# A change to a kernel

A Trainium2 kernel in Tile for eight cores. Each change is traced through the code before it is run; then its result is given, and at the end why.

## The inputs

From the reference program:

~~~python
D_MODEL = 1024
BATCH = 1
SEQ = 512
DEPTH = 2
GRID_W = 64
CTX_LEN = 256
HEAD_DIM = 64
MIX_W = D_MODEL
POOL_W = MIX_W // 4
POOL_WINDOWS = (2, 4, 8, 16)
POOL_GW = POOL_W // len(POOL_WINDOWS)
ATT_W = MIX_W // 2
ATT_HEADS = ATT_W // HEAD_DIM
ATT_KV_HEADS = max(1, ATT_HEADS // 4)
ATT_GROUP = ATT_HEADS // ATT_KV_HEADS
ATT_KV_W = ATT_KV_HEADS * HEAD_DIM
WINDOW = 128
ATT_BLOCK = 128
HG_VW = MIX_W - POOL_W - ATT_W
HG_HEADS = HG_VW // HEAD_DIM
HG_DK = HEAD_DIM
HG_DV = HEAD_DIM
HG_KW = HG_HEADS * HG_DK
HG_CHUNK = 64
IN_SIZES = (POOL_W, ATT_W, ATT_KV_W, ATT_KV_W, HG_KW, HG_KW, HG_KW, HG_VW, HG_VW)
IN_W = sum(IN_SIZES)
D_FF = 4 * D_MODEL
ROPE_BASE = 10000.0
EPS = 1e-6
NEG_BIG = -1e30
kernel_name = "hybrid_pool_swa_hgrn2_prefix_dit"
_drawn_inputs = setup_float32
def setup_float32(seed: int = 0) -> dict:
    key = jax.random.key(0)
    ks = jax.random.split(key, 20)
    nrm = lambda k, shape, s: jax.random.normal(k, shape, jnp.float32) * s
    return {
        'x': nrm(ks[0], (BATCH, SEQ, D_MODEL), 1.0),
        'c': nrm(ks[1], (BATCH, D_MODEL), 1.0),
        'ctx': nrm(ks[2], (BATCH, CTX_LEN, D_MODEL), 1.0),
        'c_ctx': nrm(ks[3], (D_MODEL,), 1.0),
        'w_ada': nrm(ks[4], (DEPTH, D_MODEL, 6 * D_MODEL), D_MODEL ** -0.5),
        'b_ada': nrm(ks[5], (DEPTH, 6 * D_MODEL), 0.02),
        'norm1_w': 1.0 + nrm(ks[6], (DEPTH, D_MODEL), 0.1),
        'w_in': nrm(ks[7], (DEPTH, D_MODEL, IN_W), D_MODEL ** -0.5),
        'pool_w': nrm(ks[8], (DEPTH, len(POOL_WINDOWS), POOL_GW, POOL_GW), POOL_GW ** -0.5),
        'pool_scale': 1.0 + nrm(ks[9], (DEPTH, POOL_W), 0.1),
        'attn_sink': nrm(ks[10], (DEPTH, ATT_HEADS), 0.5),
        'hg_lower': nrm(ks[11], (DEPTH, 2, HG_KW), 0.5),
        'hg_norm_w': 1.0 + nrm(ks[12], (DEPTH, HG_DV), 0.1),
        'w_out': nrm(ks[13], (DEPTH, MIX_W, D_MODEL), MIX_W ** -0.5),
        'norm2_w': 1.0 + nrm(ks[14], (DEPTH, D_MODEL), 0.1),
        'w_mlp1': nrm(ks[15], (DEPTH, D_MODEL, D_FF), D_MODEL ** -0.5),
        'w_mlp2': nrm(ks[16], (DEPTH, D_FF, D_MODEL), D_FF ** -0.5),
        'final_norm_w': 1.0 + nrm(ks[17], (D_MODEL,), 0.1),
    }
def setup_float32(seed=0):
    import zlib
    import numpy as np
    out = dict(_drawn_inputs(seed))
    spreads = {}
    factors = {'attn_sink': 8.0, 'hg_lower': 8.0}
    for name, (base, spread) in spreads.items():
        noise = np.random.default_rng([zlib.crc32(name.encode()), seed]).standard_normal(out[name].shape)
        drawn = base * np.exp(spread * noise) if base else spread * noise
        out[name] = __import__('jax').numpy.asarray(drawn.astype(out[name].dtype))
    for name, factor in factors.items():
        out[name] = (out[name] * factor).astype(out[name].dtype)
    return out
def setup_inputs():
    return {k: jnp.asarray(v).astype(jnp.bfloat16) for k, v in setup_float32(0).items()}
~~~

## The kernel

This version passes the check below. Parts that the changes do not touch are left out, as marked.

~~~python
from concourse import mybir, bass
import numpy as np
import ml_dtypes
AF = mybir.ActivationFunctionType
ALU = mybir.AluOpType
AX = mybir.AxisListType
BF = mybir.dt.bfloat16
F32 = mybir.dt.float32
U16 = mybir.dt.uint16
G8 = [list(range(8))]
ALL = ("core_a", "core_b", "hbm")
EPS = 1e-6
CH = 32
BIG = 1e36
def input_shard_spec():
    return {
        "x": (None, ALL, None),
        "ctx": (None, ALL, None),
        "w_ada": (None, None, ALL),
        "b_ada": (None, ALL),
        "w_mlp1": (None, None, ALL),
        "w_mlp2": (None, ALL, None),
        "attn_sink": (None, ALL),
        "hg_lower": (None, None, ("core_a", "core_b")),
        "pool_scale": (None, ALL),
    }
# ... lines 27 to 78 left out
def _mask_consts():
    s = np.arange(128)[:, None]
    t = np.arange(128)[None, :]
    same = s // CH == t // CH
    return np.stack([same & (s <= t), same & (s >= t)], 1).astype(np.uint16).reshape(128, 256)
# ... lines 84 to 99 left out
def kernel(tc, ins, outs):
# ... lines 101 to 104 left out
    class Seq:
        def __init__(self, eng, key):
            self.eng, self.key = eng, key
        def __getattr__(self, name):
            f = getattr(self.eng, name)
            def call(*a, **k):
                r = f(*a, **k)
                if track["on"]:
                    prev = track.get(self.key)
                    if prev is not None:
                        tc.add_manual_dep(r.ins, prev.ins.name, mybir.DependencyInfo(mybir.DependencyClass.NoSync, mybir.DependencyReason.SCHED_ONLY), reason="order")
                    track[self.key] = r
                return r
            return call
    act, dve, pe = Seq(nc.scalar, "act"), Seq(nc.vector, "dve"), Seq(nc.tensor, "pe")
    act.preload_act_table_set("natural_log_exp_and_others")
    with tc.sbuf_pool(name="sb", bufs=1) as sb, tc.psum_pool(name="ps", bufs=1) as ps:
        cnt = [0]
        inlayer = [None]
        def T(shape, dt=BF, name="t", tag=None, bufs=None):
            cnt[0] += 1
            if tag is None:
                if inlayer[0] is None:
                    tag = "%s_%d" % (name, cnt[0])
                else:
                    base = name if name != "t" else "%s_%s_%s" % (name, "x".join(map(str, shape)), "f" if dt == F32 else "b")
                    n = inlayer[0].get(base, 0)
                    inlayer[0][base] = n + 1
                    tag = "%s_%d" % (base, n)
            return sb.tile(shape, dt, name=tag if inlayer[0] is None else "%s_%d" % (name, cnt[0]), tag=tag, bufs=bufs)
        def P1():
            return ps.tile([128, 512], F32, name="p1", tag="p1", bufs=2)
        def PT1():
            return ps.tile([128, 512], F32, name="pt", tag="pt", bufs=1)
        def PJ():
            return ps.tile([128, 512], F32, name="pj", tag="pj", bufs=2)
        def P2():
            return ps.tile([128, 1024], F32, name="p2", tag="p2", bufs=1)
        junk = ps.tile([128, 512], F32, name="junk", tag="junk", bufs=1)
        def dep(a, b):
            tc.add_manual_dep(a.ins, b.ins.name, mybir.DependencyInfo(mybir.DependencyClass.Sync, mybir.DependencyReason.DATA), reason="paced")
        def fill(n):
            for _ in range(n):
                pe.matmul(junk[:], lhsT=ident, rhs=cb[:, 0:512], start=True, stop=True)
        def warm(n, after, src=None):
            if track["on"]:
                return
            with tc.high_priority(offset=-3000):
                for _ in range(n):
                    r = cb[:, 0:512] if src is None else src
                    m = pe.matmul(junk[:, 0:r.shape[1]], lhsT=ident, rhs=r, start=True, stop=True)
                    dep(m, after)
        gate_inst = [None]
        def ld(out, in_):
            i = nc.sync.dma_start(out=out, in_=in_)
            if gate_inst[0] is not None:
                dep(i, gate_inst[0])
        wada0 = T([128, 8, 768], name="wada", tag="wada")
        def ld_wada(w, l, j):
            ld(w[:, :, j * 256:(j + 1) * 256], ins["w_ada"][l, :, j * 256:(j + 1) * 256].rearrange("(k p) c -> p k c", p=128))
# ... lines 165 to 179 left out
        def C(n):
            return cb[:, off[n][0]:off[n][0] + off[n][1]]
# ... lines 182 to 186 left out
        VT = T([128, 44], F32)
        def load_ada1():
            w = T([128, 8, 768], name="wada", tag="wada")
            for j in range(3):
                ld_wada(w, 1, j)
            wada.append(w)
        Wqk, Wn, Wg, Wo, W1, W2 = [], [], [], [], [], []
        sinkT, plw, vecs_in = [], [], []
        def col(l, o, n):
            return ins["w_in"][l][:, bass.ds(o, n)].rearrange("(k p) c -> p k c", p=128)
        def load_qk(l):
            a = T([128, 8, 128], name="wqk", tag="wqk")
            ld(a[:, :, 0:64], col(l, pid * 64 + 256, 64))
            ld(a[:, :, 64:128], col(l, (pid // 4) * 64 + 768, 64))
            Wqk.append(a)
        def load_in(l):
            wi = ins["w_in"][l]
            if l == 1:
                load_qk(l)
            b = T([128, 8, 352], name="wn", tag="wn")
            for i, (o, n) in enumerate(((1024, 64), (1280, 64), (1536, 64))):
                ld(b[:, :, i * 64:(i + 1) * 64], col(l, (pid // 2) * 64 + o, 64))
            ld(b[:, :, 192:224], col(l, pid * 32 + 1792, 32))
            ld(b[:, :, 224:288], col(l, (pid // 4) * 64 + 896, 64))
            ld(b[:, :, 288:352], col(l, (pid // 2) * 64, 64))
            Wn.append(b)
# ... lines 213 to 230 left out
        def prep(l, after):
            sc, h = vecs_in[l]
            f = sinkT[l][0]
            dep(dve.tensor_copy(f[0:32, 2:3], sc[:]), after)
            dep(dve.tensor_copy(f[:, 3:4], h[:]), after)
        def load_out(l):
            o = T([128, 8, 1024], name="wo", tag="wo")
            wo = ins["w_out"][l]
            ld(o[0:64], wo[256:768, :].rearrange("(r p) c -> p r c", p=64))
            ld(o[64:96], wo[768:1024, :].rearrange("(r p) c -> p r c", p=32))
            ld(o[96:128], wo[0:256, :].rearrange("(r p) c -> p r c", p=32))
            Wo.append(o)
        def load_mlp(l):
            a = T([128, 8, 512], name="w1", tag="w1")
            ld(a[:], ins["w_mlp1"][l].rearrange("(k p) c -> p k c", p=128))
            b = T([128, 4, 1024], name="w2", tag="w2")
            ld(b[:], ins["w_mlp2"][l].rearrange("(k p) c -> p k c", p=128))
            W1.append(a), W2.append(b)
# ... lines 249 to 255 left out
        def load_consts():
            ld(cb[:], cb_d[:, :])
            ld(cf[:], cf_d[:, :])
            ld(mk[:].rearrange("p a b -> p (a b)"), mk_d[:, :])
            ld(bd[:].rearrange("p a b -> p (a b)"), bd_d[bass.ds(pid // 2, 1), :, :].rearrange("g p f -> (g p) f"))
            ld(hl[:].rearrange("p a b c -> p (a b c)"), ins["hg_lower"][:, :, :].rearrange("a b c -> (a b c)")[None, :].to_broadcast([128, 256]))
        load_qk(0)
        ld_wada(wada0, 0, 2)
        AT = T([128, 2, 6, 128], name="AT")
# ... lines 265 to 273 left out
        with tc.collective(replica_groups=G8, shared_outs=shared, sems=28) as cc:
            sems = list(cc.sems)
            def bcast(dst, src, **kw):
                s = sems.pop()
                inc = cc.remote_dma_broadcast_einops(dst, src, remote_sem=s, **kw)
                return lambda: cc.wait_inc(s, inc, acquire=[dst])
            def AG(dst, src):
                return bcast(dst, src, repeat="R p f -> S p R f")
            def AGT2(dst, src):
                ws = [bcast(dst[:, 4 * i:4 * i + 4].rearrange("p k (r t) -> p k r t", r=8), src[:, 4 * i:4 * i + 4], repeat="R p k t -> S p k R t") for i in range(2)]
                return lambda: [w() for w in ws]
            def AGT(dst, src):
                return bcast(dst[:].rearrange("p k (r t) -> p k r t", r=8), src[:], repeat="R p k t -> S p k R t")
            def sigm(r, z, tmp):
                act.activation(tmp, z, AF.Exp, scale=-1.0)
                act.activation(tmp, tmp, AF.Ln, bias=1.0)
                act.activation(r, tmp, AF.Exp, scale=-1.0)
# ... lines 291 to 293 left out
            def silu_c():
                vp = P1()
                pe.matmul(vp[:, 0:16], lhsT=Vc[:], rhs=ident[0:16, 0:16], start=True, stop=True)
                dve.tensor_scalar(cz[:], vp[:, 0:16], -43.0, None, ALU.max)
                sigm(ct[:], cz[:], ct[:])
                dve.tensor_tensor(sil[:].rearrange("p a b -> p (a b)"), cz[:], ct[:], ALU.mult)
            def vecs():
                vp = P1()
                pe.matmul(vp[:, 0:44], lhsT=Vn[:], rhs=ident[0:44, 0:44], start=True, stop=True)
                dve.tensor_copy(VT[:], vp[:, 0:44])
            bT = [VT[:, 0:6], VT[:, 6:12]]
            nw = [[VT[:, 12 + 8 * l:20 + 8 * l], VT[:, 28 + 8 * l:36 + 8 * l]] for l in range(2)]
            def ada_mm(l, p, js, after=None):
                for j in js:
                    for k in range(8):
                        m = pe.matmul(p[:, j * 2:(j + 1) * 2], lhsT=wada[l][:, k, j * 128:(j + 1) * 128], rhs=sil[:, :, k], start=(k == 0), stop=(k == 7))
                        if after is not None:
                            dep(m, after)
            def ada(l, p=None):
                if p is None:
                    p = P1()
                    ada_mm(l, p, range(6))
                m = T([128, 6, 2], name="mT")
                r = dve.tensor_tensor(m[:], p[:, 0:12].rearrange("p (j c) -> p j c", c=2), bT[l][:, :, None].to_broadcast([128, 6, 2]), ALU.add)
                w = AG(mallT[l][:], m[:].rearrange("p j c -> p (j c)"))
                return w, r
            def ada_post(l):
                m = mallT[l][:].rearrange("p r (j c) -> p (r j) c", c=2)
                r = {}
                for i in range(2):
                    A = T([128, 8, 2], F32)
                    B = T([128, 8, 2], F32)
                    dve.scalar_tensor_tensor(A[:], m[:, (3 * i + 1) * 8:(3 * i + 2) * 8, :], 1.0, nw[l][i][:, :, None].to_broadcast([128, 8, 2]), ALU.add, ALU.mult)
                    dve.tensor_copy(B[:], m[:, 3 * i * 8:(3 * i + 1) * 8, :])
                    r["A%d" % i], r["B%d" % i] = A, B
                return r
            def ada_gate(l, r, i, after=None):
# ... lines 331 to 336 left out
                for hf in range(2):
                    p = PJ()
                    for k in range(4):
                        m = pe.matmul(p[0:96, k * 128:(k + 1) * 128], lhsT=gm[:, hf * 4 + k, :], rhs=ident, start=True, stop=True)
# ... lines 341 to 351 left out
            def diag_rstd(a, b):
                act.activation(st[a:b, 5:6], st[a:b, 4:5], AF.Ln, bias=epst[a:b])
                act.activation(st[a:b, 6:7], st[a:b, 5:6], AF.Exp, scale=-0.5)
                act.activation(dg[a:b, a:b], ident[a:b, a:b], AF.Identity, scale=st[a:b, 6:7])
            def rstd_fin(a, b, n=3):
                dve.reduce_sum(st[a:b, 4:5], st[a:b, 0:n], axis=AX.X)
                diag_rstd(a, b)
            def modL(dst, A, B):
                px, py = PJ(), PJ()
                h = T([128, 8, 64], name="hown")
                at = {0: (px, 0), 1: (px, 1), 4: (px, 2), 5: (px, 3), 2: (py, 0), 3: (py, 1), 6: (py, 2), 7: (py, 3)}
# ... lines 363 to 377 left out
            def modT(a, b, A, B, c, after=None):
                n = b - a
                p = P1() if after is None else PT1()
                h = T([128, 8, n], name="hown")
                for k in range(8):
# ... lines 383 to 395 left out
            CHK = ((0, 512), (512, 768), (768, 1024))
            def resid(p, a, b, G, last=False, chk=CHK, after=None):
                for i, (c0, c1) in enumerate(chk):
                    cs = slice(c0, c1)
                    ty = T([96, 512], F32, name="ty", tag="ty%d" % (i % 2))
                    tv = ty[a:b, 0:c1 - c0]
                    ti = dve.tensor_tensor(tv, p[i], G[a:b, cs], ALU.mult)
                    if after is not None:
                        dep(ti, after)
                    dve.tensor_tensor(xr[a:b, cs], xr[a:b, cs], tv, ALU.add)
                    if not last:
                        pool_e.tensor_copy(xn[a:b, cs], xr[a:b, cs])
                    act.activation(tv, xr[a:b, cs], AF.Square, scale=1.0 / 32, accum_out=st[a:b, i:i + 1])
            act.activation(xn[:], xb[:], AF.Square, scale=1.0 / 32, accum_out=st[:, 4:5])
            silu_c()
            diag_rstd(0, 96)
            raw_l = modT(0, 64, None, None, 0)
            wl = AGT(hTl[0], raw_l)
            vecs()
            adp = P1()
            ada_mm(0, adp, range(6))
            dve.tensor_copy(xr[:], xb[:])
            w, gate_inst[0] = ada(0, adp)
            warm(9, gate_inst[0], wada[0][:, 0, 0:512])
            load_in(0)
            load_consts()
            load_g(0)
            gate_inst[0] = None
            w()
            mods = [ada_post(0), None]
            md = mods[0]
            wl()
            def modk(x, k, c):
                if k % 3 == 2 and c == 0:
                    return act.activation(x, x, AF.Identity, scale=md["A0"][:, k, c:c + 1], bias=md["B0"][:, k, c:c + 1])
                return dve.tensor_scalar(x, x, md["A0"][:, k, c:c + 1], md["B0"][:, k, c:c + 1], ALU.mult, ALU.add)
            for k in range(8):
                mi = modk(hTl[0][:, k, :], k, 0)
                if k == 0:
                    m0 = mi
            mcs = []
            raw_c = modT(64, 96, None, None, 1, m0)
            wc = AGT(hTc[0], raw_c)
            wc()
            for k in range(8):
                mcs.append(modk(hTc[0][:, k, :], k, 1))
            own_l = T([128, 8, 64])
            own_c = T([128, 8, 32])
            for o, rw, c in ((own_l, raw_l, 0), (own_c, raw_c, 1)):
                n = 64 if c == 0 else 32
                pool_e.tensor_tensor(o[:], rw[:], md["A0"][:, :, c:c + 1].to_broadcast([128, 8, n]), ALU.mult)
                pool_e.tensor_tensor(o[:], o[:], md["B0"][:, :, c:c + 1].to_broadcast([128, 8, n]), ALU.add)
            def qk_lat(l):
                qkl = P1()
                for k in range(8):
                    mm = pe.matmul(qkl[:], lhsT=Wqk[l][:, k, :], rhs=hTl[0][:, k, :], start=(k == 0), stop=(k == 7))
                    if k == 0:
                        gate_inst[0] = mm
                sv, inlayer[0] = inlayer[0], None
                if l == 0:
                    load_out(0)
                load_mlp(l)
                if l == 0:
                    load_ada1()
                gate_inst[0] = None
                inlayer[0] = sv
                qb = T([128, 512], name="qb")
                qbi = act.copy(qb[:], qkl[:])
                rp = P1()
                pe.matmul(rp[:], lhsT=C("rot"), rhs=qb[:], start=True, stop=True)
                t1 = T([128, 512])
                t2 = T([128, 512])
                dve.tensor_tensor(t1[:], qb[:], C("cos"), ALU.mult)
                dve.tensor_tensor(t2[:], rp[:], C("sin"), ALU.mult)
                qT = T([64, 512], name="qT")
                kT = T([64, 512], name="kT")
                dve.tensor_tensor(qT[:], t1[0:64], t2[0:64], ALU.add)
                kTi = dve.tensor_tensor(kT[:], t1[64:128], t2[64:128], ALU.add)
                return qT, kT, kTi, mm
            def lower_bound(after):
                lb = T([128, 2, 64], F32, name="lb", tag="lb")
                oml = T([128, 2, 64], F32, name="oml", tag="oml")
                dep(dve.tensor_tensor(lb[:], hl[:, 1], hl[:, 0], ALU.subtract), after)
                dve.tensor_scalar(lb[:], lb[:], -43.0, None, ALU.max)
                sigm(lb[:], lb[:], oml[:])
                dve.tensor_scalar(oml[:], lb[:], -1.0, 1.0, ALU.mult, ALU.add)
                return lb, oml
            nextl = {}
            for l in range(2):
                inlayer[0] = nextl
                nextl = {}
                ctxq = l == 0
                nt = 96 if ctxq else 64
                md = mods[l]
                def gates(l=l, md=md, nt=nt, ctxq=ctxq):
                    gp = PJ()
                    for m in range(2):
                        for k in range(8):
                            pe.matmul(gp[:, m * 96:m * 96 + 64], lhsT=Wg[l][:, k, m * 128:(m + 1) * 128], rhs=own_l[:, k, :], start=(k == 0), stop=(k == 7))
                        if ctxq:
                            for k in range(8):
                                pe.matmul(gp[:, m * 96 + 64:m * 96 + 96], lhsT=Wg[l][:, k, m * 128:(m + 1) * 128], rhs=own_c[:, k, :], start=(k == 0), stop=(k == 7))
                    gz = T([128, 2, nt], F32, name="gz")
                    gr = T([128, 2, nt], F32, name="gr")
                    gs = T([128, 8, nt], name="gs")
                    dve.tensor_scalar(gz[:], gp[:, 0:192].rearrange("p (m t) -> p m t", m=2)[:, :, 0:nt], -43.0, None, ALU.max)
                    sigm(gr[:], gz[:], gr[:])
                    dve.scalar_tensor_tensor(gz[:], gz[:], sinkT[l][0][:, 3:4], gr[:], ALU.mult, ALU.mult)
                    for r in range(8):
                        q = (r % 4) * 32
                        pool_e.tensor_copy(gs[64:96, r, :], gz[q:q + 32, r // 4, :])
                    return gs
                if l == 1:
                    gs = gs_next
                HL, HC = hTl[0], hTc[0]
                qT, kT, kTi, qmm = qk_next if l == 1 else qk_lat(0)
                zc = T([128, 6, 192], F32, name="zc", tag="x8")
                nat = T([128, 6, 160], name="nat")
                def proj_tile(ti):
                    p = PJ()[:]
                    for k in range(8):
                        if ti < 2:
                            lh = HC[:, k, ti * 128:(ti + 1) * 128]
                        else:
                            lh = HL[:, k, (ti - 2) * 128:(ti - 1) * 128]
                        pe.matmul(p[:, 0:352], lhsT=lh, rhs=Wn[l][:, k, :], start=(k == 0), stop=(k == 7))
                    dve.tensor_scalar(zc[:, ti, :], p[:, 0:192], -43.0, None, ALU.max)
                    act.copy(nat[:, ti, :], p[:, 192:352])
                sg = T([128, 6, 192], F32, name="sg", tag="x4b")
                tmp = T([128, 6, 192], F32, name="tmp", tag="x4c")
                hq = T([128, 6, 64], name="hq")
                kk = T([128, 6, 128], name="kk")
                qt = T([128, 6, 2, 64], name="qt")
                kt = T([128, 6, 2, 64], name="kt")
                vb = T([128, 6, 4, 32], name="vb")
                ZT = T([128, 6, 2, 128], name="ZT")
                Hs = T([128, 48], F32, name="Hs")
                U = T([128, 32, 24], F32, name="U", tag="x2")
                if l == 1:
                    gg = T([128, 6, 128], F32, name="gg")
                    lb, oml = lbs
                gsgn = -1.0 if l == 0 else 1.0
                rslot = {0: 0, 1: 16, 2: 8}
                last_k = [None]
                def hg_group(g, mcs=()):
                    sl = slice(2 * g, 2 * g + 2)
                    nw = 2 if l == 0 or g == 0 else 0
                    act.activation(tmp[:, sl], zc[:, sl], AF.Exp, scale=-1.0)
                    act.activation(tmp[:, sl], tmp[:, sl], AF.Ln, bias=1.0)
                    act.activation(sg[:, sl], tmp[:, sl], AF.Exp, scale=-1.0)
                    pool_e.tensor_tensor(hq[:, sl], zc[:, sl, 0:64], sg[:, sl, 0:64], ALU.mult)
                    if l == 0:
                        pool_e.tensor_scalar(kk[:, sl], sg[:, sl, 64:192], -1.0, 1.0, ALU.mult, ALU.add)
                        gsrc = tmp[:, sl, 64:192]
                    else:
                        fv = sg[:, sl, 64:192]
                        bc = lambda a: a[:].rearrange("p a b -> p (a b)")[:, None, :].to_broadcast([128, 2, 128])
                        dve.tensor_tensor(fv, fv, bc(oml), ALU.mult)
                        dve.tensor_tensor(fv, fv, bc(lb), ALU.add)
                        pool_e.tensor_scalar(kk[:, sl], fv, -1.0, 1.0, ALU.mult, ALU.add)
                        act.activation(gg[:, sl], fv, AF.Ln)
                        gsrc = gg[:, sl]
                    pool_e.tensor_tensor(vb[:, sl], nat[:, sl, None, 0:32].to_broadcast([128, 2, 4, 32]), C("vmask").rearrange("p (c v) -> p c v", c=4)[:, None, :, :].to_broadcast([128, 2, 4, 32]), ALU.mult)
                    yield
                    ep = P1()
                    epv = ep[:, 0:256].rearrange("p (d t c) -> p d t c", d=2, t=2)
                    for d in range(2):
                        pe.matmul(ep[:, d * 128:(d + 1) * 128], lhsT=cf[:, d * 128:(d + 1) * 128], rhs=gsrc[:, :, d * 64:(d + 1) * 64], start=True, stop=True)
                    for i in range(2):
                        pe.matmul(ep[:, 256 + i * 8:256 + (i + 1) * 8], lhsT=gsrc[:, i, :], rhs=cf[:, 256:264], start=True, stop=True)
                    yield
                    eq = T([128, 2, 2, 64], F32, name="eq", tag="eq", bufs=2)
                    ek = T([128, 2, 2, 64], F32, name="ek", tag="ek", bufs=2)
                    act.activation(ek[:], epv.rearrange("p d t c -> p t d c"), AF.Exp, scale=-gsgn)
                    act.activation(eq[:], epv.rearrange("p d t c -> p t d c"), AF.Exp, scale=gsgn)
                    ki = dve.scalar_tensor_tensor(kt[:, sl].rearrange("p t d c -> p (t d c)"), ek[:].rearrange("p t d c -> p (t d c)"), BIG, kk[:, sl].rearrange("p t c -> p (t c)"), ALU.min, ALU.mult)
                    warm(nw, ki)
                    last_k[0] = ki
                    dv = [ki]
                    for d in range(2):
                        dv.append(dve.scalar_tensor_tensor(qt[:, sl, d, :], eq[:, :, d, :], BIG, hq[:, sl, :], ALU.min, ALU.mult))
                    rs_ = rslot[g]
                    dv.append(dve.tensor_copy(Hs[0:64, 16 * g:16 * g + 16], ep[0:64, 256:272]))
                    dve.tensor_copy(Hs[64:128, 2 * rs_:2 * rs_ + 16], ep[64:128, 256:272][:, ::-1])
                    if mcs:
                        for d in dv:
                            dep(d, mcs[7])
                    yield
                    up = P1()
                    for i in range(2):
                        pe.matmul(up[:, i * 128:(i + 1) * 128], lhsT=kt[:, 2 * g + i].rearrange("p d c -> p (d c)"), rhs=vb[:, 2 * g + i].rearrange("p c v -> p (c v)"), start=True, stop=True)
                    inner = ctxq or g > 0
                    if inner:
                        zp = PJ()
                        for i in range(2):
                            pe.matmul(zp[:, i * 256:i * 256 + 128], lhsT=qt[:, 2 * g + i].rearrange("p d c -> p (d c)"), rhs=ident, start=True, stop=True)
                            pe.matmul(zp[:, i * 256 + 128:i * 256 + 256], lhsT=kt[:, 2 * g + i].rearrange("p d c -> p (d c)"), rhs=ident, start=True, stop=True)
                    yield
                    uv = up[:, 0:256].rearrange("p (c v) -> p v c", v=32)
                    act.copy(U[0:64, :, 8 * g:8 * g + 8], uv[0:64])
                    act.copy(U[64:128, :, rs_:rs_ + 8], uv[64:128][:, :, ::-1])
                    if inner:
                        act.copy(ZT[:, sl].rearrange("p t a b -> p (t a b)"), zp[:])
                        yield
                        aps = [PJ(), PJ()]
                        for i in range(2):
                            for d in range(2):
                                r = slice(d * 64, d * 64 + 64)
                                pe.matmul(aps[d][:, i * 128:(i + 1) * 128], lhsT=ZT[r, 2 * g + i, 1, :], rhs=ZT[r, 2 * g + i, 0, :], start=True, stop=True)
                        yield
                        for d in range(2):
                            dve.copy_predicated(AT[:, d, sl], mk[:, None, d, :].to_broadcast([128, 2, 128]), aps[d][:, 0:256].rearrange("p (t s) -> p t s", t=2))
                def qk_ctx():
                    qkc = PT1()
                    for k in range(8):
                        pe.matmul(qkc[:, 0:256], lhsT=Wqk[l][:, k, :], rhs=HC[:, k, :], start=(k == 0), stop=(k == 7))
                    kcT = T([64, 256], name="kcT")
                    dve.tensor_copy(kcT[:], qkc[64:128, 0:256])
                    qcT = None
                    if ctxq:
                        qcT = T([64, 256], name="qcT")
                        dve.tensor_scalar(qcT[:], qkc[0:64, 0:256], 0.125, None, ALU.mult)
                    return kcT, qcT
                msrc = T([128, 8, nt], name="msrc")
                hm = T([128, 8], F32)
                last_av = [None]
                sinkf, sinkb = sinkT[l]
                def att(i, qsrc, blocks, dst):
                    n = len(blocks)
                    w_ = n * 128
                    sp = P2() if n > 2 else PJ()
                    for j, (ka, m, va) in enumerate(blocks):
                        o = sp[:, j * 128:(j + 1) * 128]
                        pe.matmul(o, lhsT=qsrc, rhs=ka, start=True, stop=m is None)
                        if m is not None:
                            pe.matmul(o, lhsT=ident, rhs=m, start=False, stop=True)
                    pe.matmul(sp[:, w_:w_ + 1], lhsT=C("avg"), rhs=sinkb[:], start=True, stop=True)
                    yield
                    dve.reduce_max(hm[:, i:i + 1], sp[:, 0:w_ + 1], axis=AX.X, negate=True)
                    den = T([128, 2], F32)
                    PW = T([128, 648], name="PW", tag="PW", bufs=3)
                    PT_ = T([128, 640], name="PT", tag="PT", bufs=2)
                    act.activation(PW[:, 0:w_ + 1], sp[:, 0:w_ + 1], AF.Exp, bias=hm[:, i:i + 1], accum_out=den[:, 0:1])
                    yield
                    dve.reciprocal(den[:, 1:2], den[:, 0:1])
                    dve.tensor_scalar(PW[:, 0:w_], PW[:, 0:w_], den[:, 1:2], None, ALU.mult)
                    yield
                    tp = PT1() if n > 2 else sp
                    tb = tp[:, 0:n * 64].bitcast(BF)
                    for j in range(n):
                        pe.transpose(tb[:, j * 128:(j + 1) * 128], PW[:, j * 128:(j + 1) * 128], ident)
                    yield
                    if i % 2:
                        act.copy(PT_[:, 0:w_], tb[:, 0:w_])
                    else:
                        dve.tensor_copy(PT_[:, 0:w_], tb[:, 0:w_])
                    yield
                    for j, (ka, m, va) in enumerate(blocks):
                        vm = pe.matmul(tp[0:64, 384:512], lhsT=va, rhs=PT_[:, j * 128:(j + 1) * 128], start=(j == 0), stop=(j == n - 1))
                    last_av[0] = vm
                    yield
                    dve.tensor_copy(dst, tp[0:64, 384:512].rearrange("p (s t) -> p s t", t=dst.shape[2]))
                def att_lat(t):
                    bl = list(cblk)
                    if t > 0:
                        bl.append((kT[:, (t - 1) * 128:t * 128], C("mprev"), nat[:, 2 + t - 1, 32:96]))
                    bl.append((kT[:, t * 128:(t + 1) * 128], None, nat[:, 2 + t, 32:96]))
                    if t < 3:
                        bl.append((kT[:, (t + 1) * 128:(t + 2) * 128], C("mnext"), nat[:, 2 + t + 1, 32:96]))
                    return att(t, qT[:, t * 128:(t + 1) * 128], bl, msrc[0:64, 2 * t:2 * t + 2, 0:64])
                def att_ctx(t):
                    return att(4 + t, qcT[:, t * 128:(t + 1) * 128], cblk, msrc[0:64, 4 * t:4 * t + 4, 64:96])
                def hg_out(tiles, cs):
                    op = P1()
                    for n, ti in enumerate(tiles):
                        o = op[0:32, n * 128:(n + 1) * 128]
                        va = nat[:, ti, 0:32]
                        pe.matmul(o, lhsT=va, rhs=AT[:, 0, ti, :], start=True, stop=False)
                        pe.matmul(o, lhsT=va, rhs=AT[:, 1, ti, :], start=False, stop=False)
                        for c in range(4):
                            pe.matmul(op[0:32, n * 128 + c * 32:n * 128 + (c + 1) * 32], lhsT=ST[:, ti * 4 + c, :], rhs=ZT[:, ti, 0, c * 32:(c + 1) * 32], start=False, stop=(c == 3))
                    yield
                    act.copy(msrc[64:96, :, cs], op[0:32, 0:len(tiles) * 128].rearrange("p (s t) -> p s t", s=8))
                def pool_mix(tiles, cs):
                    dp = P1()
                    last = len(tiles) - 1
                    N = len(tiles) * 128
                    for n, ti in enumerate(tiles):
                        o = dp[0:64, n * 128:(n + 1) * 128]
                        dk = 1 if n == 0 else (2 if n == last else 0)
                        seq = [(ti, dk)]
                        if n > 0:
                            seq.append((ti - 1, 3))
                        if n < last:
                            seq.append((ti + 1, 4))
                        for i, (s, k) in enumerate(seq):
                            pe.matmul(o, lhsT=nat[:, s, 96:160], rhs=bd[:, k, :], start=(i == 0), stop=(i == len(seq) - 1))
                    dT = T([64, N])
                    act.copy(dT[:], dp[0:64, 0:N])
                    yield
                    yp = P1()
                    pe.matmul(yp[0:32, 0:N], lhsT=plw[l][:], rhs=dT[:], start=True, stop=True)
                    yield
                    dve.tensor_scalar(msrc[96:128, :, cs], yp[0:32, 0:N].rearrange("p (s t) -> p s t", s=8), sinkf[0:32, 2:3], None, ALU.mult)
                if l == 1:
                    wc = ctx_in(qmm)
                for ti in range(2, 6):
                    proj_tile(ti)
                h = [hg_group(0), hg_group(1, () if l else mcs), hg_group(2)]
                for _ in range(3):
                    next(h[1])
                next(h[2])
                if l == 1:
                    wc()
                track.update(on=True, act=None, dve=None, pe=None)
                kcT, qcT = qk_ctx()
                cblk = [(kcT[:, j * 128:(j + 1) * 128], None, nat[:, j, 32:96]) for j in range(2)]
                run = {"h%d" % i: h[i] for i in range(3)}
                run.update({"a%d" % t: att_lat(t) for t in range(4)})
                run["o"] = hg_out(range(2, 6), slice(0, 64))
                run["m"] = pool_mix(range(2, 6), slice(0, 64))
                if ctxq:
                    run.update({"c%d" % t: att_ctx(t) for t in range(2)})
                    run["u"] = hg_out(range(2), slice(64, 96))
                    run["n"] = pool_mix(range(2), slice(64, 96))
                order = (
                    "p0 a0 a0 h2 p1 h2 h0 g a0 h1 a1 a0 h1 a0 a1 h1 a0 h1 a1 h0 "
                    "a0 a2 a1 h2 a1 a2 h0 a1 h2 a2 a1 h0 a3 a2 h0 a2 a3 h2 F a2 "
                    "h0 h2 a3 a2 S a3 m a3 a3 h0 T m c0 c0 o a3 m o c0 c1 "
                    "c0 c1 c0 c1 c0 c1 c0 u n c1 n u c1 c1 n x0 x1 "
                    if l == 0 else
                    "p0 a0 a0 h2 p1 h2 h0 a0 h1 a1 a0 h1 a0 a1 h1 a0 h1 a1 h0 a0 "
                    "a2 a1 h2 a1 a2 h0 a1 h2 a2 a1 h0 a3 a2 h0 a2 a3 F a2 h2 a3 "
                    "h2 S a3 a2 m a3 a3 T m m o o a3 x0 "
                )
                for tok in order.split():
                    if tok in run:
                        next(run[tok], None)
                    elif tok[0] == "f":
                        fill(int(tok[1:]))
                    elif tok[0] == "p":
                        proj_tile(int(tok[1:]))
                    elif tok == "g":
                        track["on"] = False
                        prep(l, last_k[0])
                        gs = gates()
                        track["on"] = True
                    elif tok[0] == "x":
                        track["on"] = False
                        ada_gate(l, md, int(tok[1:]), last_av[0])
                        track["on"] = True
                    elif tok == "F":
                        Fs = T([128, 24], F32)
                        pool_e.memset(Fs[:], -1e4 * gsgn)
                        dve.tensor_tensor(Fs[:, 0:23], Hs[:, 1:47:2], Hs[:, 2:48:2], ALU.add)
                        FF = T([128, 32, 24], F32, name="FF", tag="x4")
                        act.activation(FF[:], Fs[:, None, :].to_broadcast([128, 32, 24]), AF.Exp, scale=gsgn)
                    elif tok == "S":
                        S0 = T([128, 32, 24])
                        dve.tensor_tensor_scan(S0[:].rearrange("p v c -> p (v c)"), U[:].rearrange("p v c -> p (v c)"), FF[:].rearrange("p v c -> p (v c)"), 0.0, ALU.add, ALU.mult)
                    elif tok == "T":
                        ST = T([128, 24, 32])
                        pool_e.memset(ST[:, 0:8], 0.0)
                        dve.tensor_copy(ST[0:64, 1:24].rearrange("p c v -> p v c"), S0[0:64, :, 0:23])
                        pool_e.tensor_copy(ST[64:128, 0:7].rearrange("p c v -> p v c"), S0[64:128, :, 0:7][:, :, ::-1])
                        dve.tensor_copy(ST[64:128, 8:24].rearrange("p c v -> p v c"), S0[64:128, :, 7:23][:, :, ::-1])
                for gen in run.values():
                    assert next(gen, 0) == 0
                track["on"] = False
                wm = bcast(mix[l][:], msrc[:], rearrange="R P S F -> S P R F")
                if l == 0:
                    sv, inlayer[0] = inlayer[0], None
                    load_in(1)
                    load_g(1)
                    inlayer[0] = sv
                wm()
                if l == 1:
                    fnw = T([64, 1024], name="fnw", tag="x4")
                    ld(fnw[:], ins["final_norm_w"][:][None, :].to_broadcast([64, 1024]))
                MX = mix[l]
                h8 = slice(64, 96)
                sq = T([128, 8, nt], name="sq", tag="x4c")
                warm(3, dve.tensor_tensor(sq[h8], MX[h8], MX[h8], ALU.mult))
                mp = P1()
                sqv = sq[h8].rearrange("p (h e) t -> p h e t", e=2)
                for e in range(2):
                    pe.matmul(mp[h8, 0:4 * nt], lhsT=C("ones64")[h8], rhs=sqv[:, :, e, :], start=(e == 0), stop=(e == 1))
                rs = T([128, 4, nt], F32, name="rs")
                act.activation(rs[h8], mp[h8, 0:4 * nt].rearrange("p (h t) -> p h t", h=4), AF.Ln, bias=epst[h8])
                rb = T([128, 4, nt], name="rb")
                warm(2, act.activation(rb[h8], rs[h8], AF.Exp, scale=-0.5))
                g4 = gs[h8].rearrange("p (h e) t -> p h e t", e=2)
                mg = T([128, 8, nt], name="mg")
                dve.tensor_tensor(mg[h8], MX[h8], gs[h8], ALU.mult)
                dve.tensor_tensor(MX[h8].rearrange("p (h e) t -> p h e t", e=2), mg[h8].rearrange("p (h e) t -> p h e t", e=2), rb[h8, :, None, :].to_broadcast([32, 4, 2, nt]), ALU.mult)
                yp = []
                for (c0, c1), pt_ in zip(CHK, (P1(), P1(), PT1())):
                    yp.append(pt_[0:nt, 0:c1 - c0])
                    for r in range(8):
                        last_wo = pe.matmul(yp[-1], lhsT=MX[:, r, :], rhs=Wo[l][:, r, c0:c1], start=(r == 0), stop=(r == 7))
                warm(8, last_wo)
                if l == 1:
                    ada_gate(l, md, 1, last_wo)
                resid(yp, 0, nt, md["G0"])
                rstd_fin(0, nt)
                own2, wl = modL(hTl[1], md["A1"], md["B1"])
                if ctxq:
                    own2c = modT(64, 96, md["A1"], md["B1"], 1)
                    wc = AGT(hTc[1], own2c)
                    ap1 = PT1()
                    ada_mm(1, ap1, range(6), last_wo)
                    w, _ = ada(1, ap1)
                    w()
                    mods[1] = ada_post(1)
                def mlp1(H, n, nsl):
                    N = 8 * n
                    hid = T([128, 4, nsl, 8, 16], name="hid", tag="x4b" if nsl == 4 else "hidc")
                    pts = [P1(), P1(), PJ(), PJ()] if nsl == 4 else None
                    if nsl == 4:
                        for kh in range(2):
                            for ft in range(4):
                                if kh == 1 and ft == 3:
                                    gate_mm[0] = mm
                                for k in range(4 * kh, 4 * kh + 4):
                                    mm = pe.matmul(pts[ft][:], lhsT=W1[l][:, k, ft * 128:(ft + 1) * 128], rhs=H[:, k, :], start=(k == 0), stop=(k == 7))
                                    if k == 4 and ft == 0 and l == 0:
                                        gate_inst[0] = mm
                                        load_out(1)
                                        gate_inst[0] = None
                    for ft in range(4):
                        if nsl == 4:
                            p = pts[ft][:]
                        else:
                            p = PJ()[:, 0:N]
                            for k in range(8):
                                pe.matmul(p, lhsT=W1[l][:, k, ft * 128:(ft + 1) * 128], rhs=H[:, k, :], start=(k == 0), stop=(k == 7))
                        rl = T([128, N], name="rl", tag="rl%d" % N, bufs=2)
                        act.activation(rl[:], p, AF.Relu)
                        rv = rl[:].rearrange("p (r t a) -> p t r a", r=8, a=16)
                        dve.tensor_tensor(hid[:, ft], rv, rv, ALU.mult)
                    return hid
                def mlp2(hid, nsl, dst):
                    src = T([128, nsl, 1024], name="rssrc", tag="x8" if nsl == 4 else "x4")
                    ws = []
                    for t in range(nsl):
                        pp = P2() if nsl == 2 else None
                        for hf in range(2):
                            p = (PJ() if hf else P1())[:] if nsl == 4 else pp[:, hf * 512:(hf + 1) * 512]
                            for ft in range(4):
                                pe.matmul(p, lhsT=hid[:, ft, t].rearrange("p r a -> p (r a)"), rhs=W2[l][:, ft, hf * 512:(hf + 1) * 512], start=(ft == 0), stop=(ft == 3))
                            if nsl == 4:
                                if hf == 0:
                                    act.copy(src[:, t, 0:512], p)
                                else:
                                    dve.tensor_copy(src[:, t, 512:1024], p)
                        if nsl == 2:
                            act.copy(src[:, t], pp[:])
                        ws.append(bcast(dst[:, t, :], src[:, t, :], rearrange="R (S a) c -> S (R a) c"))
                    return ws
                def rs_add(ws, dst, a, b, G, last=False, after=None):
                    n = b - a
                    chk = CHK if a == 0 else ((0, 512), (512, 1024))
                    if a == 0:
                        pts = [P1(), P1(), PT1()]
                        p = [pt_[a:b, 0:c1 - c0] for (c0, c1), pt_ in zip(CHK, pts)]
                    else:
                        p2 = P2()
                        p = [p2[a:b, c0:c1] for c0, c1 in chk]
                    for t in range(len(ws)):
                        ws[t]()
                        so = off["sel"][0] + t * 64
                        for i, (c0, c1) in enumerate(chk):
                            pe.matmul(p[i], lhsT=cb[:, so:so + n], rhs=dst[:, t, c0:c1], start=(t == 0), stop=(t == len(ws) - 1))
                    resid(p, a, b, G, last, chk, after)
                    rstd_fin(a, b, len(chk))
                wl()
                hid = mlp1(hTl[1], 64, 4)
                ws = mlp2(hid, 4, rsl[l])
                if ctxq:
                    wc()
                    hidc = mlp1(hTc[1], 32, 2)
                    rs_add(ws, rsl[l], 0, 64, md["G1"])
                    m1 = mods[1]
                    own_l, wl = modL(hTl[0], m1["A0"], m1["B0"])
                    wsc = mlp2(hidc, 2, rsc)
                    prep(1, gate_mm[0])
                    lbs = lower_bound(gate_mm[0])
                    sv, inlayer[0] = inlayer[0], nextl
                    gs_next = gates(1, m1, 64, False)
                    wl()
                    qk_next = qk_lat(1)
                    inlayer[0] = sv
                    def ctx_in(after, rs_add=rs_add, wsc=wsc, G=md["G1"], m1=m1):
                        rs_add(wsc, rsc, 64, 96, G, False, after)
                        own_c = modT(64, 96, m1["A0"], m1["B0"], 1, after)
                        return AGT(hTc[0], own_c)
                else:
                    rs_add(ws, rsl[l], 0, 64, md["G1"], True)
            inlayer[0] = None
            fo = T([128, 512], name="fo")
            for i in range(2):
                cs = slice(i * 512, (i + 1) * 512)
                hsl = slice(i * 64, (i + 1) * 64)
                dve.scalar_tensor_tensor(fo[hsl], xr[0:64, cs], st[0:64, 6:7], fnw[:, cs], ALU.mult, ALU.mult)
                wf = AG(fin[hsl], fo[hsl])
                wf()
                nc.sync.dma_start(out=outs[0][0][:, cs].rearrange("(r p) c -> p r c", p=64), in_=fin[hsl])
~~~

## The check

Each version is built for the chip and then run in the instruction-level simulator with its race detector on. The run must end, and the outputs must be finite and agree with the reference within bounds. A version can fail by a data race, a semaphore race, a deadlock, NaN or inf, wrong values, a read of memory that it has not written, or a refusal by the build. The simulator fills memory that was never written with NaN and refuses most reads of bytes that still belong to an earlier tile. Tile gives a tile its slot at its first write; tiles of one tag take their slots in the order in which the code first writes them, while other ready work may be reordered; a deadlock over slots is found when the kernel is built.

## Change 1, to the kernel above

~~~diff
--- before.py
+++ after.py
@@ -597,7 +597,8 @@
                     if inner:
                         act.copy(ZT[:, sl].rearrange("p t a b -> p (t a b)"), zp[:])
                         yield
-                        aps = [PJ(), PJ()]
+                        ap_ = PJ()
+                        aps = [ap_[:, 0:256], ap_[:, 256:512]]
                         for i in range(2):
                             for d in range(2):
                                 r = slice(d * 64, d * 64 + 64)
@@ -645,7 +646,7 @@
                     for j in range(n):
                         pe.transpose(tb[:, j * 128:(j + 1) * 128], PW[:, j * 128:(j + 1) * 128], ident)
                     yield
-                    if i % 2:
+                    if i in (1, 2, 3, 5):
                         act.copy(PT_[:, 0:w_], tb[:, 0:w_])
                     else:
                         dve.tensor_copy(PT_[:, 0:w_], tb[:, 0:w_])
@@ -719,14 +720,15 @@
                     run["u"] = hg_out(range(2), slice(64, 96))
                     run["n"] = pool_mix(range(2), slice(64, 96))
                 order = (
-                    "p0 a0 a0 h2 p1 h2 h0 g a0 h1 a1 a0 h1 a0 a1 h1 a0 h1 a1 h0 "
-                    "a0 a2 a1 h2 a1 a2 h0 a1 h2 a2 a1 h0 a3 a2 h0 a2 a3 h2 F a2 "
-                    "h0 h2 a3 a2 S a3 m a3 a3 h0 T m c0 c0 o a3 m o c0 c1 "
-                    "c0 c1 c0 c1 c0 c1 c0 u n c1 n u c1 c1 n x0 x1 "
+                    "p0 a0 a0 h2 p1 a0 a0 h2 a0 a1 h1 a1 a0 h0 f2 h0 a0 h1 a1 a2 "
+                    "f2 h0 a1 a2 h0 h0 a1 h1 F h2 a2 a1 h1 h2 a1 a3 f2 a2 a2 a3 "
+                    "S h2 a2 g c0 a2 h2 a3 T a3 c0 a3 o f2 a3 o a3 m c0 c1 "
+                    "c0 c1 c0 c1 c0 m c1 c0 m c1 h0 c1 h0 c1 u n u n n x0 "
+                    "x1 "
                     if l == 0 else
-                    "p0 a0 a0 h2 p1 h2 h0 a0 h1 a1 a0 h1 a0 a1 h1 a0 h1 a1 h0 a0 "
-                    "a2 a1 h2 a1 a2 h0 a1 h2 a2 a1 h0 a3 a2 h0 a2 a3 F a2 h2 a3 "
-                    "h2 S a3 a2 m a3 a3 T m m o o a3 x0 "
+                    "p0 a0 a0 h2 p1 a0 a0 h2 a0 a1 h1 a1 a0 h0 f2 h0 a0 h1 a1 a2 "
+                    "f2 h0 a1 a2 h0 h0 a1 h1 F h2 a2 a1 h1 h2 a1 a3 f2 a2 a2 a3 "
+                    "S h2 a2 f2 a2 h2 a3 T a3 f2 a3 m o a3 o m a3 m x0 "
                 )
                 for tok in order.split():
                     if tok in run:
~~~

### Trace

1. The diff, hunk by hunk.
   - In `hg_group`, `aps = [PJ(), PJ()]` becomes one `ap_ = PJ()` cut into `ap_[:, 0:256]` and `ap_[:, 256:512]`. It touches tag "pj" (bufs=2, one 2 KiB bank each).
   - In `att`, `if i % 2` becomes `if i in (1, 2, 3, 5)`. Only i=2 moves, its `PT_` copy going from VectorE to ScalarE.
   - `order` is rewritten for both layers, with `f2` tokens (`fill`, junk bank), a later `g` in layer 0, and new positions for h, a, c, o, m. It touches tags p1, pt, pj, p2, PW, PT, eq, ek.

2. First hunk, shapes. `ap_` is [128, 512] F32, and `aps[d][:, i * 128:(i + 1) * 128]` lands at columns 0, 256, 128, 384 for (i,d) = (0,0), (0,1), (1,0), (1,1). The reader `aps[d][:, 0:256].rearrange("p (t s) -> p t s", t=2)` takes exactly those 256 columns per d. All columns are written before they are read, and the total is 512 fp32 = one bank. Indices close.

3. First hunk, accumulate bits. Each matmul has `start=True, stop=True`, so each is its own group. The Trainium skill's PSUM page says that the first matmul's flag clears bits, not data, over the bank. No later matmul without the flag targets these columns, so the sums themselves are not disturbed by the clearing.

4. First hunk, array rows. Operands are `lhsT=ZT[r, 2 * g + i, 1, :]`, `rhs=ZT[r, 2 * g + i, 0, :]` with `r = slice(d * 64, d * 64 + 64)`. For d=0 the contraction lies on partitions 0..63, for d=1 on 64..127. Both have K=64, M=128, N=128. These are two different row tiles of one tiling mode, and the output covers all 128 partitions, all four quadrants, in both cases.
   Before, d=0 and d=1 held separate `PJ()` tiles, hence separate banks. Now (0,0), (0,1), (1,0), (1,1) issue back to back on TensorE, alternating row tiles, into one bank.
   Question: does anything order (0,0)'s write against (0,1)'s? Both are PE instructions with no semaphore between them; the `Seq` wrapper adds only a `NoSync` edge, which fixes issue order. The Trainium skill's TensorE page says that matmuls on distinct row groups run concurrently, starting about 4 ns apart, while N=128 streams for over 50 ns. Completion in program order does not prevent the overlap.
   The skill's PSUM page states that different row tiles may not access one PSUM bank at the same time, that software must keep them apart, and that such writes raise PSUM_COLLISION from 4 fp32 columns up. Here there are 128 columns. Tile's bank tracking leaves two TensorE instructions to queue order, which does not cover row tiles. The suspicion stays open as a fault: a PSUM bank conflict, first met in group 1 of layer 0 (the first `h1` at its sixth segment).

5. Is the same pattern elsewhere, which would show it to be tolerated? In `att`, scores have `lhsT=qsrc` on rows 0..63 and the mask has `lhsT=ident` on 128 rows: their rows overlap, so they are not disjoint row tiles. `hg_out` uses K=128 for `va` and `ST`. `mp[h8]` uses rows 64..95 for both e. `ep`, `up`, `zp` use K=128. Only the changed lines put rows 0..63 and 64..127 into one bank.

6. Second hunk. `act.copy(PT_[:, 0:w_], tb[:, 0:w_])` for i=2 reads bf16 from PSUM and writes bf16 to SBUF; w_=640. ScalarE may read any dtype in PSUM at element alignment, and i=1 already has that form and width. Closed.

7. Third hunk, segment counts. `hg_group` has 7 segments when `inner`, else 5; h1 starts with 3 done and h2 with 1.
   - Layer 0: h0 has 7 tokens, h1 4, h2 6, a0..a3 and c0, c1 7 each, o and u 2, m and n 3. All finish, so `assert next(gen, 0) == 0` holds.
   - Layer 1: h0 has 5 (not inner), h1 4, h2 6, a0..a3 7, o 2, m 3. Closed.

8. Third hunk, data order. `F` reads `Hs`, written in third segments: h0's third precedes `F`, as do h1's and h2's. `S` reads `U`, written in fifth segments: h0 5, h1 5 and h2 5 all precede `S` ("h1 h2 a1 a3 ... S"). `T` follows `S`; `o` follows `T` and the seventh segments of h1 and h2, which fill `AT` for tiles 2..5. `u` follows h0's seventh. p0 and p1 precede h0's first and a0's value matmul. `prep` runs in `g`, before m's third segment reads `sinkf[0:32, 2:3]`. Closed.

9. Third hunk, slots.
   - pt (1): a0's seventh precedes a1's fourth, a1's seventh precedes a2's fourth, a2's seventh precedes a3's fourth.
   - p2 (1): a1 starts after a0's second, a2 after a1's second, a3 after a2's second.
   - p1 (2): the maximum is up of h1 with ep of h0, later op of u with dp of n. Two slots suffice.
   - pj (2), layer 0: h1's aps with h2's zp, both released at "h1 h2". Then h2's aps, gates and c0: gates frees its bank by its own `dve.tensor_scalar`, and h2's seventh segment does not depend on c0. Then c0 and c1 hold both banks. c0's seventh comes before h0's sixth, which now needs one bank, not two. Then h0's seventh and c1's seventh precede `x0`.
   - PW (3) and PT (2): at most two are live.
   No slot cycle appears.

10. Third hunk, `f2`. `tok[0] == "f"` gives `fill(2)`, writing `junk[:]` with K=128 into its own bank; the bank is not read. `F` is uppercase and does not match. Closed. Partly left out: `ada_gate` runs in the same late place, after all banks of pj can be freed by printed lines.

11. Weighing. Order, slots, indices and the ScalarE copy close. The remaining finding is the shared bank in `ap_`: matmuls from row tiles 0 and 64 write the same bank and quadrants, with only issue order between them, in every inner group of both layers. Values need not be wrong in a simulator that computes in order, so the question is whether its race detector covers this conflict; the chip's rule is explicit and the fault occurs on every schedule that issues them adjacently. The forecast is a PSUM bank conflict, reported as a data race.

Verdict before the run: it fails with a data race (chance of passing: 30 in 100).

### Result

The version failed with a data race.

~~~text
concourse.bass_interp.WorkerRaceCondition: Worker process crashed during simulation: 1 (exit code 1), 2 (exit code 1), 3 (exit code 1), 4 (exit code 1), 5 (exit code 1), 6 (exit code 1), 8 (exit code 1)
Worker 1 raised bass_rust.PsumBankConflict: PSUM bank conflict (core 0): PE WRITE(pj_586) and the earlier PE WRITE(pj_586) both use PSUM bank 4, partitions 0-31, and nothing orders them: the earlier instruction is PE instruction #400 and engine PE is only synchronized with PE instructions through #356. PSUM collision: two Tensor Engine matmuls from different row tiles (stationary operands at SBUF partitions 0 and 64, tiling mode 64x128) write the same PSUM bank quadrant (partitions 0-127 and 0-127) without ordering. The PE array runs different row tiles of one tiling mode concurrently; on trn2 [cut]
Prior Instruction I-587 :  PE Matmult out=[dt.float32@pj_586_set:[[512, 128], [1, 128]]] in=[dt.bfloat16@ZT_66_352_set+512:[[1536, 64], [1, 128]], dt.bfloat16@ZT_66_352_set+640:[[1536, 64], [1, 128]]] start_tensor_calc=True stop_tensor_calc=True tile_size=(64, 128) tile_position=(0, 0) ldweights=False  layer=timed_kernel
Current Instruction I-588 :  PE Matmult out=[dt.float32@pj_586_set+256:[[512, 128], [1, 128]]] in=[dt.bfloat16@ZT_66_352_set+98816:[[1536, 64], [1, 128]], dt.bfloat16@ZT_66_352_set+98944:[[1536, 64], [1, 128]]] start_tensor_calc=True stop_tensor_calc=True tile_size=(64, 128) tile_position=(64, 0) ldweights=False  layer=timed_kernel
Prior Instruction Traceback:
File "kernel.py", line 735, in kernel
next(run[tok], None)
File "kernel.py", line 605, in hg_group
pe.matmul(aps[d][:, i * 128:(i + 1) * 128], lhsT=ZT[r, 2 * g + i, 1, :], rhs=ZT[r, 2 * g + i, 0, :], start=True, stop=True)
File "kernel.py", line 111, in call
r = f(*a, **k)
Curren
~~~

## Trying a fix

Step 4 found this. Bank 4 is `ap_` (`pj_586`). Prior I-587, PE instruction #400, has `tile_position=(0, 0)`, d=0, column 0. Current I-588 has (64, 0), d=1, column 256. PE is synchronized with itself only through #356. The message is cut after "on trn2".

~~~diff
--- before.py
+++ after.py
@@ -598,6 +598,5 @@
                         act.copy(ZT[:, sl].rearrange("p t a b -> p (t a b)"), zp[:])
                         yield
-                        ap_ = PJ()
-                        aps = [ap_[:, 0:256], ap_[:, 256:512]]
+                        aps = [PJ(), P1()]
                         for i in range(2):
                             for d in range(2):
~~~

Each row tile now has its own bank, and tag "pj" still gives one. Two `PJ()` would deadlock: c1 holds one until its seventh segment, yet `h0`'s sixth precedes c1's sixth on TensorE. Tag "p1" peaks at two, h1's `aps[1]` beside h2's `up`; at `h0`'s sixth, `m` has finished and `u` has not begun. The PSUM total stays at eight banks. A fault that the first one hid in the new order is the remaining risk. Chance of passing: 85 in 100.

The patched version passed the check.

The run confirms that separate banks clear the conflict and that the new `order` builds and agrees with the reference; the patched version was not run on a chip. The patch cures the fault. It gives up the single bank of the first hunk: `aps` again takes two, one from each tag. The deadlock forecast for two `PJ()` was reasoned, not run. The ScalarE copy and the new `order` passed together, neither tested alone.

## Why change 1 failed

The rule comes from the message and the Trainium skill's PSUM page: matmuls from different row tiles of one tiling mode must not write one bank quadrant unordered, even at disjoint columns. Before the change, `[PJ(), PJ()]` gave each row tile its own bank; the two writes of one d share a row tile.

A chip would be harmed: the skill reports error 1004 at four or more fp32 columns per matmul, and here there are 128 (not run).

The trace in hindsight. Step 4 decided it and holds: it set the row tiles at 0 and 64 against the single bank, and saw that the `NoSync` edge gives issue order only. The token counts of step 7 hold too. Step 9's remark that `h0`'s sixth segment "now needs one bank, not two" also bears on the repair: the patched version keeps that count for tag "pj" by taking the other bank from "p1". Step 5's closing "Only the changed lines put rows 0..63 and 64..127 into one bank" goes past the print: matmuls in `ada_gate`, `modL` and `modT` are partly left out, and the rows of `sinkb` are not shown. The result settles step 11's doubt whether the race detector covers this conflict. The patched version keeps the new `order` and the ScalarE copy, so no second fault shows there in the simulator.

To carry over. When two PSUM tiles are merged into one bank, compare the start partitions of the stationary operands of all matmuls that will write it: where these are different row tiles of one tiling mode and the outputs share a quadrant, issue order on TensorE does not separate the writes, even at disjoint columns.
